# A change to a kernel

A Trainium2 kernel in Tile. Each change is traced through the code before it is run; then its result is given, and at the end why.

## The reference

~~~python
import jax, jax.numpy as jnp
from jax import lax
import numpy as np
D_MODEL = 1024
BATCH = 1
SEQ = 512
DEPTH = 2
N_META = 16
N_A_LAYERS = DEPTH // 2
N_B_LAYERS = DEPTH - N_A_LAYERS
POOL_WINDOWS = (2, 4, 8, 16)
POOL_GROUP = D_MODEL // len(POOL_WINDOWS)
SB_HEADS = 16
SB_HEAD_DIM = D_MODEL // SB_HEADS
Q_BLOCK = 128
PEER_HEADS = 8
PEER_N_KEYS = 128
PEER_N_EXPERTS = PEER_N_KEYS * PEER_N_KEYS
PEER_TOPK = 16
PEER_QUERY_DIM = 256
PEER_HALF = PEER_QUERY_DIM // 2
PEER_CHUNK = 16
EPS = 1e-6
kernel_name = "yoco_pool_stickbreak_peer"
def rmsnorm(x, g):
    xf = x.astype(jnp.float32)
    y = xf * lax.rsqrt(jnp.mean(xf * xf, axis=-1, keepdims=True) + EPS)
    return (y * g.astype(jnp.float32)).astype(x.dtype)
def pool_mixer(h, w_pool, scale):
    L = h.shape[1]
    hf = h.astype(jnp.float32)
    pos = jnp.arange(L)
    outs = []
    for g, w in enumerate(POOL_WINDOWS):
        hg = hf[..., g * POOL_GROUP:(g + 1) * POOL_GROUP]
        c = jnp.cumsum(hg, axis=1)
        c_prev = jnp.pad(c, ((0, 0), (w, 0), (0, 0)))[:, :L]
        cnt = jnp.minimum(pos + 1, w).astype(jnp.float32)[None, :, None]
        pooled = ((c - c_prev) / cnt - hg).astype(h.dtype)
        outs.append(jnp.einsum('bsc,cd->bsd', pooled, w_pool[g]))
    return jnp.concatenate(outs, axis=-1) * scale
def stick_breaking(q, k, v):
    B, L, H, dh = q.shape
    pad = (-L) % Q_BLOCK
    Lp = L + pad
    nblk = Lp // Q_BLOCK
    pw = ((0, 0), (pad, 0), (0, 0), (0, 0))
    qb = jnp.pad(q, pw).reshape(B, nblk, Q_BLOCK, H, dh).transpose(1, 0, 3, 2, 4)
    kp = jnp.pad(k, pw).transpose(0, 2, 1, 3)
    vp = jnp.pad(v, pw).transpose(0, 2, 1, 3)
    key_pos = jnp.arange(Lp)
    key_real = key_pos >= pad
    scale = SB_HEAD_DIM ** -0.5
    def block(args):
        q_blk, i = args
        q_pos = i * Q_BLOCK + jnp.arange(Q_BLOCK)
        z = jnp.einsum('bhqd,bhkd->bhqk', q_blk, kp,
                       preferred_element_type=jnp.float32) * scale
        valid = (key_pos[None, :] < q_pos[:, None]) & key_real[None, :]
        log_keep = jnp.where(valid, jax.nn.log_sigmoid(-z), 0.0)
        after = lax.cumsum(log_keep, axis=3, reverse=True) - log_keep
        log_w = jax.nn.log_sigmoid(z) + after
        wgt = jnp.where(valid, jnp.exp(log_w), 0.0)
        return jnp.einsum('bhqk,bhkd->bqhd', wgt.astype(v.dtype), vp)
    out = lax.map(block, (qb, jnp.arange(nblk)))
    out = out.transpose(1, 0, 2, 3, 4).reshape(B, Lp, H * dh)
    return out[:, pad:]
def peer(h, w_query, sub_keys, u, v):
    B, L, D = h.shape
    nchunk = L // PEER_CHUNK
    hc = h.reshape(B, nchunk, PEER_CHUNK, D).transpose(1, 0, 2, 3)
    def chunk(hx):
        q = jnp.einsum('btd,dq->btq', hx, w_query).reshape(
            B, PEER_CHUNK, PEER_HEADS, 2, PEER_HALF)
        s = jnp.einsum('bthpc,hpnc->bthpn', q, sub_keys,
                       preferred_element_type=jnp.float32)
        top_s, top_i = lax.top_k(s, PEER_TOPK)
        cand_s = (top_s[..., 0, :, None] + top_s[..., 1, None, :]).reshape(
            B, PEER_CHUNK, PEER_HEADS, PEER_TOPK * PEER_TOPK)
        cand_i = (top_i[..., 0, :, None] * PEER_N_KEYS + top_i[..., 1, None, :]).reshape(
            B, PEER_CHUNK, PEER_HEADS, PEER_TOPK * PEER_TOPK)
        best_s, best_pos = lax.top_k(cand_s, PEER_TOPK)
        expert = jnp.take_along_axis(cand_i, best_pos, axis=-1)
        gate = jax.nn.softmax(best_s, axis=-1)
        u_sel = jnp.take(u, expert, axis=0)
        v_sel = jnp.take(v, expert, axis=0)
        act = jax.nn.gelu(jnp.einsum('btd,bthkd->bthk', hx, u_sel,
                                     preferred_element_type=jnp.float32), approximate=False)
        return jnp.einsum('bthk,bthkd->btd', (gate * act).astype(h.dtype), v_sel)
    y = lax.map(chunk, hc)
    return y.transpose(1, 0, 2, 3).reshape(B, L, D)
def setup_inputs(seed: int = 0) -> dict:
    key = jax.random.key(seed)
    ks = jax.random.split(key, 16)
    f = jnp.float32
    D = D_MODEL
    nrm = lambda k, shape, s: jax.random.normal(k, shape, f) * s
    return {
        "x": jax.random.normal(ks[0], (BATCH, SEQ, D), f),
        "meta_tokens": nrm(ks[1], (N_META, D), 1.0),
        "norm_mix": 1.0 + nrm(ks[2], (DEPTH, D), 0.02),
        "norm_ffn": 1.0 + nrm(ks[3], (DEPTH, D), 0.02),
        "pool_w": nrm(ks[4], (N_A_LAYERS, len(POOL_WINDOWS), POOL_GROUP, POOL_GROUP), POOL_GROUP ** -0.5),
        "pool_scale": 0.5 + nrm(ks[5], (N_A_LAYERS, D), 0.05),
        "kv_norm": 1.0 + nrm(ks[6], (D,), 0.02),
        "w_kv": nrm(ks[7], (D, 2 * D), D ** -0.5),
        "k_norm": 1.0 + nrm(ks[8], (SB_HEAD_DIM,), 0.02),
        "w_q": nrm(ks[9], (N_B_LAYERS, D, D), D ** -0.5),
        "q_norm": 1.0 + nrm(ks[10], (N_B_LAYERS, SB_HEAD_DIM), 0.02),
        "w_o": nrm(ks[11], (N_B_LAYERS, D, D), D ** -0.5),
        "peer_wq": nrm(ks[12], (DEPTH, D, PEER_HEADS * PEER_QUERY_DIM), D ** -0.5),
        "peer_keys": nrm(ks[13], (DEPTH, PEER_HEADS, 2, PEER_N_KEYS, PEER_HALF), PEER_HALF ** -0.5),
        "peer_u": nrm(ks[14], (DEPTH, PEER_N_EXPERTS, D), D ** -0.5),
        "peer_v": nrm(ks[15], (DEPTH, PEER_N_EXPERTS, D), 0.25),
    }
def reference(x, meta_tokens, norm_mix, norm_ffn, pool_w, pool_scale, kv_norm, w_kv, k_norm,
              w_q, q_norm, w_o, peer_wq, peer_keys, peer_u, peer_v):
    B = x.shape[0]
    meta = jnp.broadcast_to(meta_tokens[None].astype(x.dtype), (B, N_META, D_MODEL))
    h = jnp.concatenate([meta, x], axis=1)
    L = h.shape[1]
    k_sh = None
    v_sh = None
    for layer in range(DEPTH):
        hn = rmsnorm(h, norm_mix[layer])
        if layer < N_A_LAYERS:
            mix = pool_mixer(hn, pool_w[layer], pool_scale[layer])
        else:
            j = layer - N_A_LAYERS
            q = jnp.einsum('bld,de->ble', hn, w_q[j]).reshape(B, L, SB_HEADS, SB_HEAD_DIM)
            q = rmsnorm(q, q_norm[j])
            mix = jnp.einsum('ble,ed->bld', stick_breaking(q, k_sh, v_sh), w_o[j])
        h = h + mix
        h = h + peer(rmsnorm(h, norm_ffn[layer]), peer_wq[layer], peer_keys[layer],
                     peer_u[layer], peer_v[layer])
        if layer == N_A_LAYERS - 1:
            kv = jnp.einsum('bld,de->ble', rmsnorm(h, kv_norm), w_kv)
            k_sh = rmsnorm(kv[..., :D_MODEL].reshape(B, L, SB_HEADS, SB_HEAD_DIM), k_norm)
            v_sh = kv[..., D_MODEL:].reshape(B, L, SB_HEADS, SB_HEAD_DIM)
    return h[:, N_META:]
_drawn_inputs = setup_inputs
def setup_inputs(seed=0):
    import zlib
    import numpy as np
    out = dict(_drawn_inputs(seed))
    spreads = {}
    factors = {'norm_mix': 2.785, 'kv_norm': 3.449, 'k_norm': 6.424, 'q_norm': 6.15}
    for name, (base, spread) in spreads.items():
        noise = np.random.default_rng([zlib.crc32(name.encode()), seed]).standard_normal(out[name].shape)
        drawn = base * np.exp(spread * noise) if base else spread * noise
        out[name] = __import__('jax').numpy.asarray(drawn.astype(out[name].dtype))
    for name, factor in factors.items():
        out[name] = (out[name] * factor).astype(out[name].dtype)
    return out
~~~

## The kernel

This version passes the check below. Parts that the changes do not touch are left out, as marked.

~~~python
from contextlib import ExitStack
import concourse.bass as bass
import concourse.tile as tile
from concourse import mybir
from concourse._compat import with_exitstack
# ... lines 6 to 11 stand in the diff
AF = mybir.ActivationFunctionType
ALU = mybir.AluOpType
AX = mybir.AxisListType
PSUM = bass.MemoryType.PSUM
DRAM = bass.MemoryType.DRAM
P = 128
D = 1024
KC = D // P
S = 512
NT = S // P
NM = 16
H = 8
NK = 128
TK = 16
NE = NK * NK
AH = 16
DH = 64
# ... lines 29 to 34 stand in the diff
ALAG = 3
JG = 4
# ... lines 37 to 49 stand in the diff
    nc = tc.nc
    v, sc, pe, gp, sy = nc.vector, nc.scalar, nc.tensor, nc.gpsimd, nc.sync
    cp = ctx.enter_context(tc.tile_pool(name="cp", bufs=1, reuse_waits="tile"))
    dram = ctx.enter_context(tc.tile_pool(name="dram", bufs=1, reuse_waits="tile", space=DRAM))
    def const(shape, dt, name):
# ... lines 55 to 60 stand in the diff
    iota_b = const([P, TK], BF, "iota_b")
    own = const([P, AH], F32, "own")
    rr = const([P, H, NM], F32, "rr")
    gkv = const([P, KC], F32, "gkv")
    gmx = const([P, KC], F32, "gmx")
    mhalf = const([P, 8], F32, "mhalf")
    gp.memset(mhalf, -0.5)
    hx = [const([P, D], F32, f"hx{i}") for i in range(NT)]
    hm = const([P, D], F32, "hm")
    sy.dma_start(hm, meta)
    sy.dma_start(hx[0], x[0, :P, :])
    dense = [i for i in range(NT) if i not in GATHERED]
# ... lines 73 to 83 stand in the diff
    n_lo = const([P, KC, S + NM], F32R, "n_lo")
    def bcast_row(t, row):
        n = row.shape[-1]
        sy.dma_start(t, bass.AP(tensor=row.tensor, offset=row.offset, ap=[[0, P], [1, n]]))
    def rstd_of(pool, t, junk="junk"):
        junk = pool.tile([P, D], BF, name=junk)
        ss = pool.tile([P, 2], F32, name="ss")
        sc.activation(junk, t, AF.Square, accum_out=ss[:, 0:1])
        gp.tensor_scalar(ss[:, 1:2], ss[:, 0:1], 1.0 / D, EPS, ALU.mult, ALU.add)
        r = pool.tile([P, 1], F32, name="rstd")
        return r, gp.tensor_tensor(r, ss[:, 1:2], mhalf[:, :1], ALU.pow)
    def norm_split(pool, psp, i, t, gain=None, xn=None, dst=None, pt_name="pt", junk="junk"):
        hi, lo, c0, n = dst or (n_hi, n_lo, i * P, P if i < NT else NM)
# ... lines 97 to 99 left out
        if gain is None:
            v.tensor_scalar(xn, t, r, None, ALU.mult)
        else:
            v.scalar_tensor_tensor(xn, t, r, gain, ALU.mult, ALU.mult)
        for b in range(2):
            pt = psp.tile([P, 4, P], F32, name=pt_name, bufs=2)
            for k in range(4):
                kk = 4 * b + k
                pe.transpose(pt[:, k, :n], xn[:n, kk * P:(kk + 1) * P], ident[:n, :n])
            hs = hi[:, 4 * b:4 * b + 4, c0:c0 + n]
            sc.activation(hs, pt[:, :, :n], AF.Copy)
            v.tensor_sub(lo[:, 4 * b:4 * b + 4, c0:c0 + n], pt[:, :, :n], hs.bitcast(F32))
        return ready
    def mm3(ps, whi, wlo, xhi, xlo, kc):
        for k in range(kc):
            pe.matmul(ps, whi(k), xhi(k), start=k == 0, stop=False)
            pe.matmul(ps, whi(k), xlo(k), start=False, stop=False)
            last = pe.matmul(ps, wlo(k), xhi(k), start=False, stop=k == kc - 1)
        return last
    def pool_mixer(gain, normed):
        with tc.tile_pool(name="pm", bufs=1, reuse_waits="tile") as s1, \
                tc.tile_pool(name="pm2", bufs=2, reuse_waits="tile") as sp, \
                tc.tile_pool(name="pmps", bufs=2, reuse_waits="tile", space=PSUM) as psp:
            gt = s1.tile([P, KC], F32, name="gmix")
            sy.dma_start(gt, bass.AP(tensor=norm_mix.tensor, offset=norm_mix.offset, ap=[[1, P], [P, KC]]))
            iota_f = s1.tile([P, P], F32, name="iota_f")
# ... lines 126 to 132 stand in the diff
                v.tensor_scalar(pj, pi, n, None, op)
                pf = s1.tile([P, 1], F32, name=name)
                v.tensor_copy(pf, pj)
                if name == "head":
                    for g in range(2):
                        v.tensor_scalar(own[:, 8 * g:8 * g + 8], iota_f[:, :8], pf, None, ALU.is_equal)
                else:
                    v.tensor_scalar(rr, iota_f[:, :NM].unsqueeze(1).to_broadcast([P, H, NM]), pf, None,
                                    ALU.is_equal)
            pw = s1.tile([P, 4, 2, 256], F32, name="pw")
            sy.dma_start(pw, pool_w[0].rearrange("g (c p) d -> p g c d", p=P))
            scale = s1.tile([P, D], F32, name="pscale")
            bcast_row(scale, pool_scale[0])
            for i in range(1, NT):
                sy.dma_start(hx[i], x[0, i * P:(i + 1) * P, :])
            bcast_row(gain, norm_ffn[0])
            for t, src in ((gkv, kv_norm), (gmx, norm_mix[1])):
                sy.dma_start(t, bass.AP(tensor=src.tensor, offset=src.offset, ap=[[1, P], [P, KC]]))
            def band(name, n, cols, shift):
                b = s1.tile([P, 4, cols], F32, name=name)
                for gi in range(4):
                    w = 2 << gi
                    gp.memset(b[:n, gi], 1.0 / w)
                    gp.affine_select(out=b[:n, gi], in_=b[:n, gi], pattern=[[-1, cols]], compare_op=ALU.is_ge,
                                     fill=0.0, base=w - 1 - shift, channel_multiplier=1)
                return b
            def causal(b, n, cols):
                gp.affine_select(out=b[:n], in_=b[:n], pattern=[[0, 4], [1, cols]], compare_op=ALU.is_ge,
                                 fill=0.0, base=0, channel_multiplier=-1)
                v.tensor_sub(b[:n], b[:n], ident[:n, :cols].unsqueeze(1).to_broadcast([n, 4, cols]))
            first = s1.tile([P, 4, NM], F32, name="first")
# ... lines 164 to 182 left out
            def pre(i):
                t = hm if i == NT else hx[i]
                r, _ = rstd_of(sp, t)
                xms[i] = sp.tile([P, D], F32, name="xm", bufs=NT + 1)
                v.tensor_scalar(xms[i], t, r, None, ALU.mult)
            def mixed(i, t, before_i):
# ... lines 189 to 191 left out
                for b in range(2):
                    pt = psp.tile([P, 4, P], F32, name="pp")
                    for k in range(4):
                        kk = 4 * b + k
                        ks = slice(kk * P, (kk + 1) * P)
                        now = main if i < NT else first
                        pe.matmul(pt[:, k, :n], xn[:n, ks], now[:n, kk // 2, :], start=True, stop=prev is None,
                                  skip_group_check=True)
                        if prev is not None:
                            m = NM if i == 0 else P
                            before = tail_m if i == 0 else tail
                            pe.matmul(pt[:, k, :NM], prev[:m, ks], before[:m, kk // 2, :], start=False, stop=True,
                                      skip_group_check=True)
                    if i < NT:
                        sc.activation(pooled[:, 4 * b:4 * b + 4], pt, AF.Copy)
                    else:
                        sc.activation(pooled[:, 4 * b:4 * b + 4].rearrange("p k (h t) -> p k h t", t=NM),
                                      pt[:, :, :NM].unsqueeze(2).to_broadcast([P, 4, H, NM]), AF.Copy)
                for half in range(2):
                    ps = psp.tile([P, 512], F32, name="pmix")
                    for gg in range(2):
                        gi = 2 * half + gg
                        for c in range(2):
                            pe.matmul(ps[:, gg * 256:(gg + 1) * 256], pooled[:, 2 * gi + c, :], pw[:, gi, c, :],
                                      start=c == 0, stop=c == 1)
                    cs = slice(half * 512, (half + 1) * 512)
                    v.tensor_add(t[:, cs], t[:, cs], ps)
            def normalized(i):
                norm_split(sp, psp, i, hm if i == NT else hx[i], gain, normed.get(i))
            pre(NT)
            pre(0)
            clear_gates(0, 0, 6)
            fold()
            for i in range(1, NT):
                pre(i)
                clear_gates(0, i, 6)
            mixed(NT, hm, None)
            clear_gates(0, 4, 6)
            mixed(0, hx[0], NT)
            clear_gates(0, 5, 6)
            mixed(1, hx[1], 0)
            normalized(NT)
            normalized(0)
            for i in range(2, NT):
                mixed(i, hx[i], i - 1)
                normalized(i - 1)
    def peer(layer, with_meta, gain, hn_nat, kp, up, finish):
        gathered = list(GATHERED)
        gout = gouts[layer]
        aout = [dram.tile([P, ND], F32, name=f"aout{layer}_{j}") for j in range(NK)]
        SM = S + NM if with_meta else S
        hi, lo = n_hi, n_lo
        with ExitStack() as cl:
            psu = cl.enter_context(tc.tile_pool(name="psu", bufs=2, reuse_waits="tile", space=PSUM))
            gr = cl.enter_context(tc.tile_pool(name="gr", bufs=1, reuse_waits="tile"))
            vmark, amark, pmark, todo = [], [], [], []
            def load_w(src):
                w = up.tile([P, KC, P], F32, name="w32", bufs=W32)
                sy.dma_start(w, src)
                whi = up.tile([P, KC, P], F32R, name="w_hi", bufs=2)
                wlo = up.tile([P, KC, P], F32R, name="w_lo", bufs=2)
                amark.append(sc.activation(whi, w, AF.Copy))
                vmark.append(v.tensor_sub(wlo, w, whi.bitcast(F32)))
                return w, whi, wlo
            ahead = {}
            def drained(g):
                while True:
                    try:
                        next(g)
                    except StopIteration as e:
                        return e.value
            def weight(key, following=None):
                for kk in (key, following):
                    if kk is not None and kk not in ahead:
                        src = peer_ut if kk[0] == "u" else peer_wq
                        ahead[kk] = load_w(src[layer, kk[1]])
                return ahead.pop(key)
            def u_parts(j, spill, following=None):
                w, whi, wlo = weight(("u", j), following)
                ps = psu.tile([P, S], F32, name="psu")
                n = 0
                for k in range(KC):
                    for a, b, st, en in ((whi, hi, k == 0, False), (whi, lo, False, False),
                                         (wlo, hi, False, k == KC - 1)):
                        m = pe.matmul(ps[:, :ND], a[:, k, :], b[:, k, :ND], start=st, stop=en)
                        n += 1
                        if n == 3 * KC:
                            pmark.append(m)
                        elif n * UPARTS % (3 * KC) == 0:
                            yield
                ac = up.tile([P, ND], F32, name="ac", bufs=FRONT + 2)
                sc.activation(ac, ps[:, :ND], AF.Gelu)
                if spill:
                    sc.dma_start(aout[j], ac)
                return ac
            def u_step(j, spill, following=None):
                return drained(u_parts(j, spill, following))
            to_scatter = []
# ... lines 290 to 304 stand in the diff
                                  reason="gates")
            def scatter(count):
                for _ in range(min(count, len(to_scatter))):
                    h, n, at, gate = to_scatter.pop(0)
                    x = gp.indirect_dma_start(out=gout, out_offset=bass.IndirectOffsetOnAxis(ap=at, axis=0),
                                              in_=gate, in_offset=None, compute_op=ALU.add)
                    if issued:
                        after(x, issued[0], sync=False)
                    issued.append(x)
                    earlier = placed[n, h - 1] if h else cleared[layer]
                    for e in earlier:
                        after(x, e)
                    tc.declare_no_dep(x.ins, group=f"gates{layer}", keep=[e.ins for e in earlier],
                                      reason="one head's slots of a token are distinct experts")
                    tc.add_to_no_dep_group(f"gates{layer}", x.ins)
                    placed.setdefault((n, h), []).append(x)
            def gather_rows(i, h, i1, i2, gate, ns, acc, first):
                ef = gr.tile([P, TK], F32, name="ef", bufs=2)
                v.tensor_scalar(ef, i1, float(NK), float(layer * NE), ALU.mult, ALU.add)
                ei = gr.tile([P, TK], I32, name=f"ei{i}_{h}")
                v.tensor_add(ei, ef, i2)
                todo.extend((i, ei[:, q:q + 1], gate[:, q:q + 1], acc, first and q == 0) for q in range(ns))
            def row_steps():
                flight = []
                def fetch():
                    item = todo.pop(0)
                    row = gr.tile([P, 2 * D], F32, name="row", bufs=NROW)
                    x = gp.indirect_dma_start(out=row, out_offset=None, in_=peer_uv,
# ... lines 333 to 337 left out
                while todo or flight:
# ... lines 339 to 341 left out
                    row, i, _, gate, acc, first = flight.pop(0)
# ... lines 343 to 351 left out
                    wt = gr.tile([P, 1], F32, name="gwt", bufs=2)
# ... lines 353 to 360 left out
            def row_step():
                if not stepping:
                    if not todo:
                        return False
                    stepping.append(row_steps())
                if next(stepping[0], 0):
                    return True
                stepping.clear()
                return row_step()
            with ExitStack() as c1:
                tp = c1.enter_context(tc.tile_pool(name="tp", bufs=1, reuse_waits="tile"))
                ps1 = c1.enter_context(tc.tile_pool(name="ps1", bufs=2, reuse_waits="tile", space=PSUM))
# ... lines 373 to 382 left out
                def select(tmp, outp, tag, tvi, tii, nh):
# ... lines 384 to 403 left out
                    v.scalar_tensor_tensor(a, shifted(3), 2.0, s4, ALU.subtract, ALU.max)
                    v.scalar_tensor_tensor(a, shifted(2), 8.0, a, ALU.subtract, ALU.max)
                    v.scalar_tensor_tensor(a, shifted(1), 24.0, a, ALU.subtract, ALU.max)
                    v.tensor_scalar(u, a, 2.0, 48.0, ALU.mult, ALU.add)
                    v.tensor_scalar(w, a, 4.0, 32.0, ALU.mult, ALU.add)
                    v.tensor_tensor(u, u, w, ALU.min)
                    v.tensor_scalar(w, a, 8.0, 16.0, ALU.mult, ALU.add)
                    v.tensor_tensor(u, u, w, ALU.min)
                    v.scalar_tensor_tensor(u, a, 16.0, u, ALU.mult, ALU.min)
                    vmark.append(v.tensor_sub(b, bp, u))
                    tib = tmp.tile([P, nh, 2, TK], BF, name=f"tib{nh}")
                    v.tensor_copy(tib, tii)
                    for half, sel in ((0, a), (1, b)):
                        oh = tmp.tile([P, ns, TK], BF, name=f"oh{nh}")
                        v.tensor_tensor(oh, iota_b.unsqueeze(1).to_broadcast([P, ns, TK]),
                                        sel.unsqueeze(2).to_broadcast([P, ns, TK]), ALU.is_equal)
                        o4 = oh.rearrange("p (h s) a -> p h s a", h=nh)
                        v.tensor_tensor(o4, o4, tib[:, :, half, :].unsqueeze(2).to_broadcast([P, nh, TK, TK]),
                                        ALU.mult)
                        ir = tmp.tile([P, ns], F32, name=f"i{half}_{nh}", bufs=2)
                        v.tensor_reduce(ir, oh, AX.X, ALU.add)
                        res.append(ir)
                    b3 = bv.rearrange("p (h s) -> p h s", h=nh)
                    dd, gate = st("dd"), outp.tile([P, ns], F32, name=f"{tag}gate")
                    v.tensor_tensor(dd.rearrange("p (h s) -> p h s", h=nh), b3,
                                    b3[:, :, 0:1].to_broadcast([P, nh, TK]), ALU.subtract)
                    sc.activation(dd, dd, AF.Exp)
                    sm = tmp.tile([P, NT], F32, name="sm")[:, :nh]
                    v.tensor_reduce(sm, dd.rearrange("p (h s) -> p h s", h=nh), AX.X, ALU.add)
                    v.reciprocal(sm, sm)
                    v.tensor_tensor(gate.rearrange("p (h s) -> p h s", h=nh),
# ... lines 435 to 440 stand in the diff
                with ExitStack() as cq:
                    qp = cq.enter_context(tc.tile_pool(name="qp", bufs=1, reuse_waits="tile"))
                    keys = qp.tile([P, 2 * H, NK], F32, name="keys")
                    sy.dma_start(keys, peer_keys[layer])
                    if with_meta:
                        zq = qp.tile([P, 2 * H, H, NM], F32, name="zq")
                        psq = cq.enter_context(tc.tile_pool(name="psq", bufs=2, reuse_waits="tile", space=PSUM))
                        gp.memset(zq, 0.0)
                    plan = []
                    nu = 0
                    for _ in range(LEAD[layer]):
                        plan.append(("u", nu))
                        nu += 1
                    for h in range(H):
                        plan += [("w", 2 * h), ("w", 2 * h + 1)]
                        td += WQ_DVE
                        tu += WQ_PE[layer]
                        while tu < td and h > 0:
                            plan.append(("u", nu))
                            nu += 1
                            tu += ucost
                    plan.append(("u", nu))
                    plan.reverse()
                    while plan[-1][0] == "u":
                        u_step(plan.pop()[1], True, plan[-1])
                        j0 += 1
                    norm_split(gr, ps1, NT - 1, hx[NT - 1], gain, hn_nat[NT - 1], pt_name="ps1", junk="prod")
                    ym = kp.tile([P, D], F32, name="gain") if with_meta else None
                    for h in range(H):
                        qts = []
                        for pp in range(2):
# ... lines 472 to 475 left out
                            if with_meta:
# ... lines 477 to 483 left out
                                sc.activation(qt[:, :half], ps[:, :half], AF.Copy)
                                sc.activation(qt[:, half:], ps2[:, :S - half], AF.Copy)
                                sc.activation(zq[:, hp, h, :], ps2[:, S - half:], AF.Copy)
                            else:
                                mm3(ps, lambda k: whi[:, k, :], lambda k: wlo[:, k, :],
                                    lambda k: hi[:, k, :S], lambda k: lo[:, k, :S], KC)
                                sc.activation(qt, ps, AF.Copy)
                            qts.append(qt)
                        tv = qp.tile([P, NT, 2, TK], F32, name="tv", bufs=2)
                        ti = qp.tile([P, NT, 2, TK], U32, name="ti", bufs=2)
                        for i2 in range(0, NT, 2):
                            pss = ps1.tile([P, 2, 2, NK], F32, name="ps1")
                            for ii in range(2):
                                for pp in range(2):
                                    pe.matmul(pss[:, ii, pp, :], qts[pp][:, (i2 + ii) * P:(i2 + ii + 1) * P],
                                              keys[:, 2 * h + pp, :], start=True, stop=True)
                            s = qp.tile([P, 2, 2, NK], F32, name="s", bufs=3)
                            sc.activation(s, pss, AF.Copy)
                            for ii in range(2):
                                for pp in range(2):
                                    top16(qp, s[:, ii, pp, :], NK, tv[:, i2 + ii, pp, :], ti[:, i2 + ii, pp, :])
                        while len(plan) > 1 and plan[-1][0] == "u":
                            u_step(plan.pop()[1], True, plan[-1])
# ... lines 507 to 513 stand in the diff
                    if with_meta:
                        pss = ps1.tile([P, 2, 2, NK], F32, name="ps1")
                        for pp in range(2):
                            for h in range(H):
                                pe.matmul(pss[:, 0, pp, :], zq[:, 2 * h + pp].rearrange("p g t -> p (g t)"),
                                          keys[:, 2 * h + pp, :], start=h == 0, stop=h == H - 1)
                        s = qp.tile([P, 2, 2, NK], F32, name="s", bufs=3)
                        sc.activation(s[:, 0], pss[:, 0], AF.Copy)
                        for pp in range(2):
# ... lines 523 to 544 stand in the diff
                order += [("u", j) for j in late[:FRONT]]
                for q in range(max(len(late) + 1 - FRONT, len(early), len(late))):
                    if q + FRONT < len(late):
                        order.append(("u", late[q + FRONT]))
                    if q < len(early):
                        order.append(("v", early[q]))
                    if q < len(late):
                        order.append(("v", late[q]))
                vs = [j for k, j in order if k == "v"]
                kept = {}
                def v_step(j):
                    r0 = layer * NE + j * NK
                    v32 = vp.tile([P, D], F32, name="v32", bufs=V32)
                    sy.dma_start(v32, peer_uv[r0:r0 + NK, D:])
                    if j in kept:
                        ac = kept.pop(j)
                    else:
                        ac = vp.tile([P, ND], F32, name="ac2", bufs=3)
# ... lines 563 to 571 stand in the diff
                    vlo = vp.tile([P, D], F32R, name="v_lo")
# ... lines 573 to 579 stand in the diff
                    vmark.append(v.tensor_sub(wlo, wt, whi.bitcast(F32)))
                    def weighted(n):
                        ts = slice(n * P, (n + 1) * P)
                        for wp, vq, st, en in ((whi, vhi, j == vs[0], False), (whi, vlo, False, False),
                                               (wlo, vhi, False, j == vs[-1])):
                            for half in range(2):
                                pe.matmul(y[n][half], wp[:, ts], vq[:, half * 512:(half + 1) * 512],
                                          start=st, stop=en)
                    return weighted
                def added(n):
                    i = dense[n]
                    for half in range(2):
                        cs = slice(half * 512, (half + 1) * 512)
                        v.tensor_add(hx[i][:, cs], hx[i][:, cs], y[n][half])
                        finish(i, cs)
                last = []
                for kind, j in order:
                    if kind == "u":
                        kept[j] = u_step(j, False)
                    else:
                        weighted = v_step(j)
                        if j in vs[-2:]:
                            last.append(weighted)
                        else:
                            for n in range(nd):
                                weighted(n)
                    tu += ucost
                    while tr < tu and row_step():
                        tr += ROW_PERIOD[layer] / 8
                while row_step():
                    pass
# ... lines 611 to 618 left out
            if with_meta:
                rps = cl.enter_context(tc.tile_pool(name="rps", bufs=1, reuse_waits="tile", space=PSUM))
# ... lines 621 to 627 left out
    def attention():
        with ExitStack() as ca:
            kvp = ca.enter_context(tc.tile_pool(name="kvp", bufs=1, reuse_waits="tile", side="right"))
# ... lines 631 to 636 left out
            with tc.tile_pool(name="kvc", bufs=1, reuse_waits="tile") as s1, \
                    tc.tile_pool(name="kvw", bufs=2, reuse_waits="tile") as sp, \
                    tc.tile_pool(name="kvps", bufs=4, reuse_waits="tile", space=PSUM) as psp:
# ... lines 640 to 685 left out
                def place(i, c, kn, which):
                    pt = psp.tile([P, 4, P], F32, name="pt", bufs=2)
                    with tc.issue_after(marks[-1].ins):
                        for q in range(2):
                            pe.transpose(pt[:, q, :], kn[:, q * P:(q + 1) * P], ident)
                    prs = slice(2 * c, 2 * c + 2)
                    cols = slice(i * P, (i + 1) * P)
                    if which == "q":
                        sc.activation(qt[:, prs, cols], pt[:, :2], AF.Copy, scale=gq)
                    elif i == NT:
                        sc.activation(kzm[:, prs, :], pt[:, :2], AF.Copy, scale=gk)
                    else:
                        v.tensor_scalar(kz[DH:, prs, 1, cols], pt[DH:, :2], gk[DH:], None, ALU.mult)
                        sc.activation(kz[:DH, prs, 0, cols], pt[:DH, :2], AF.Copy, scale=gk[:DH])
                waiting = []
                for c in range(D // CW):
                    for which, src, g, n in (("k", w_kv, gkv, NT + 1), ("q", w_q[0], gmx, NT)):
                        w = chunks.pop((which, c), None) or load_chunk(src, c, g)
                        for i in order + [NT] * (n > NT):
                            waiting.append((i, c, head_normed(i, c, project(i, w), which), which))
                            if len(waiting) > KLAG:
                                place(*waiting.pop(0))
                for c in range(D // CW):
                    w = load_chunk(w_kv, D // CW + c, gkv)
                    cs = slice(c * CW, (c + 1) * CW)
                    for i in range(NT + 1):
                        ps = project(i, w)
                        if waiting:
                            place(*waiting.pop(0))
# ... lines 715 to 722 left out
            with tc.tile_pool(name="at", bufs=3, reuse_waits="tile") as sp, tc.tile_pool(name="atc", bufs=1) as s1, \
                    tc.tile_pool(name="atps", bufs=5, reuse_waits="tile", space=PSUM) as psz, \
                    tc.tile_pool(name="atpo", bufs=2, reuse_waits="tile", space=PSUM) as pso, \
                    tc.tile_pool(name="atpm", bufs=1, reuse_waits="tile", space=PSUM) as psm:
                ntri = s1.tile([P, P], F32, name="ntri")
                gp.memset(ntri, -1.0)
                gp.affine_select(out=ntri, in_=ntri, pattern=[[-1, P]], compare_op=ALU.is_ge, fill=0.0,
                                 base=0, channel_multiplier=1)
# ... lines 731 to 736 left out
                gp.affine_select(out=negm, in_=negm, pattern=[[1, P]], compare_op=ALU.is_ge, fill=-1.0e30,
                                 base=-1, channel_multiplier=-1)
# ... lines 739 to 824 left out
                with tc.issue_after(tables.ins):
                    units = [(pr, kb, a) for pr in range(KC) for kb in range(NT - 1, -1, -1) for a in range(2)]
                    waiting, later = [], []
                    n = 0
                    while n < len(units) or waiting or later:
                        if n < len(units):
                            mark, *rest = scores(*units[n])
                            waiting.append((*units[n], *rest))
                        with tc.issue_after(mark.ins):
                            if len(waiting) > ALAG or (waiting and n >= len(units)):
                                u = waiting.pop(0)
# ... lines 836 to 840 left out
                            while later and later[0][0] <= n:
                                _, f, pr = later.pop(0)
                                f(pr)
                        n += 1
    def attention_out(gain, normed):
        with tc.tile_pool(name="wo", bufs=2, reuse_waits="tile", side="right") as sp, \
                tc.tile_pool(name="wops", bufs=4, reuse_waits="tile", space=PSUM) as psp:
# ... lines 848 to 876 left out
    with tc.tile_pool(name="k0", bufs=1, reuse_waits="tile") as k0, \
            tc.tile_pool(name="up", bufs=1, reuse_waits="tile") as up:
# ... lines 879 to 883 left out
    with tc.tile_pool(name="k1", bufs=1, reuse_waits="tile") as k1, \
            tc.tile_pool(name="up", bufs=1, reuse_waits="tile") as up:
# ... lines 886 to 890 left out
def kernel(x, meta_tokens, norm_mix, norm_ffn, pool_w, pool_scale, kv_norm, w_kv, k_norm,
# ... lines 892 to 895 left out
    ins = dict(
# ... lines 897 to 907 left out
    for name, a in ins.items():
        a = np.ascontiguousarray(a)
        arrays[f"in_{name}_dram"] = a
        args.append(nc.dram_tensor(f"in_{name}_dram", a.shape, mybir.dt.from_np(a.dtype),
# ... lines 912 to 917 left out
~~~

## The check

Each version is built for the chip and then run in the instruction-level simulator with its race detector on. The run must end, and the outputs must be finite and agree with the reference within bounds. A version can fail by a data race, a semaphore race, a deadlock, NaN or inf, wrong values, a read of memory that it has not written, or a refusal by the build. The simulator fills memory that was never written with NaN and refuses most reads of bytes that still belong to an earlier tile. Tile gives a tile its slot at its first write; tiles of one tag take their slots in the order in which the code first writes them, while other ready work may be reordered; a deadlock over slots is found when the kernel is built.

## Change 1, to the kernel above

~~~diff
--- before.py
+++ after.py
@@ -6,6 +6,7 @@
 from concourse.masks import make_identity
 F32 = mybir.dt.float32
 F32R = mybir.dt.float32r
+F16 = mybir.dt.float16
 BF = mybir.dt.bfloat16
 I32 = mybir.dt.int32
 U32 = mybir.dt.uint32
@@ -29,6 +30,11 @@
 EPS = 1e-6
 LOWEST = -3.0e38
 NCAND = 80
+GSCALE = 32768.0
+TB = 32
+BUILT = 1
+TG = 4
+GLAG = 2
 FRONT = 3
 UPARTS = 4
 KLAG = 3
@@ -37,13 +43,14 @@
 NROW = 4
 W32 = 3
 V32 = 3
-ROW_PERIOD = (12.0, 13.0)
-WQ_DVE = 27.5
+ROW_PERIOD = (12.0, 13.5)
+ROWS_A = 2
+WQ_DVE = 33.0
 WQ_PE = (15.5, 14.5)
 GATHERED = (3,)
 LEAD = (2, 2)
-EARLY = 122
-SCATTER_A = 27
+EARLY = 118
+SCATTER_A = 17
 @with_exitstack
 def trunk_kernel(ctx: ExitStack, tc: tile.TileContext, x, meta, norm_mix, norm_ffn, pool_w, pool_scale,
                  kv_norm, w_kv, k_norm, w_q, q_norm, w_o, peer_wq, peer_keys, peer_ut, peer_uv, out):
@@ -55,6 +62,7 @@
         return cp.tile(shape, dt, name=name)
     ident = const([P, P], F32, "ident")
     make_identity(nc, ident)
+    iota_x = const([P, P, TG], F16, "iota_x")
     tok = const([P, NT], F32, "tok")
     zero = const([P, 512], F32, "zero")
     gp.memset(zero, 0.0)
@@ -73,11 +81,14 @@
     nd = len(dense)
     assert dense == list(range(nd))
     ND = nd * P
-    gouts = [dram.tile([P * NK * ND, 1], F32, name=f"gout{layer}") for layer in range(2)]
+    NB = P // TB
+    NS = nd - BUILT
+    gbuilt = [dram.tile([P, BUILT * NB, NK, TB], F32, name=f"gbuilt{layer}") for layer in range(2)]
+    gouts = [dram.tile([P * NS * NB * NK * TB, 1], F32, name=f"gout{layer}") for layer in range(2)]
     cleared = [[], []]
     def clear_gates(layer, part, parts):
         g = gouts[layer].rearrange("(p c f) o -> p c (f o)", p=P, f=512)
-        n = NK * ND // 512 // parts
+        n = NK * NS * P // 512 // parts
         cleared[layer].append(sc.dma_start(g[:, part * n:(part + 1) * n, :],
                                            zero.unsqueeze(1).to_broadcast([P, n, 512])))
     n_hi = const([P, KC, S + NM], F32R, "n_hi")
@@ -126,7 +137,15 @@
             gp.iota(iota_f, pattern=[[1, P]], base=0, channel_multiplier=0, allow_small_or_imprecise_dtypes=True)
             pi = s1.tile([P, 1], I32, name="pi")
             gp.iota(pi, pattern=[[0, 1]], base=0, channel_multiplier=1)
-            gp.iota(tok, pattern=[[P, NT]], base=0, channel_multiplier=1, allow_small_or_imprecise_dtypes=True)
+            v.tensor_copy(iota_x, iota_f.unsqueeze(2).to_broadcast([P, P, TG]))
+            blk = s1.tile([P, 1], I32, name="blk")
+            v.tensor_scalar(blk, pi, TB.bit_length() - 1, None, ALU.logical_shift_right)
+            at0 = s1.tile([P, 2], F32, name="at0")
+            v.tensor_copy(at0[:, 0:1], blk)
+            v.tensor_copy(at0[:, 1:2], pi)
+            v.scalar_tensor_tensor(tok[:, 0:1], at0[:, 0:1], float(NK * TB - TB), at0[:, 1:2], ALU.mult, ALU.add)
+            for n in range(1, NS):
+                v.tensor_scalar(tok[:, n:n + 1], tok[:, 0:1], float(n * NB * NK * TB), None, ALU.add)
             v.tensor_copy(iota_b, iota_f[:, :TK])
             for op, n, name in ((ALU.logical_shift_right, 4, "head"), (ALU.bitwise_and, NM - 1, "slot")):
                 pj = s1.tile([P, 1], I32, name=f"{name}_i")
@@ -290,15 +309,16 @@
             placed = {}
             issued = []
             def gates_out(h, i1, i2, gate):
-                ef = gr.tile([P, nd, TK], F32, name="gf", bufs=2)
-                at = gr.tile([P, nd * TK], I32, name=f"at{h}")
-                ds = slice(0, nd * TK)
-                v.scalar_tensor_tensor(ef, i1[:, ds].rearrange("p (n q) -> p n q", q=TK), float(ND),
-                                       tok[:, :nd].unsqueeze(2).to_broadcast([P, nd, TK]), ALU.mult, ALU.add)
-                v.scalar_tensor_tensor(at, i2[:, ds], float(NK * ND), ef.rearrange("p n q -> p (n q)"),
+                ds = slice(BUILT * TK, nd * TK)
+                ef = gr.tile([P, NS, TK], F32, name="gf", bufs=2)
+                at = gr.tile([P, NS * TK], I32, name=f"at{h}")
+                v.scalar_tensor_tensor(ef, i1[:, ds].rearrange("p (n q) -> p n q", q=TK), float(TB),
+                                       tok[:, :NS].unsqueeze(2).to_broadcast([P, NS, TK]), ALU.mult, ALU.add)
+                v.scalar_tensor_tensor(at, i2[:, ds], float(NS * NB * NK * TB), ef.rearrange("p n q -> p (n q)"),
                                        ALU.mult, ALU.add)
-                to_scatter.extend((h, n, at[:, n * TK + q:n * TK + q + 1], gate[:, n * TK + q:n * TK + q + 1])
-                                  for n in range(nd) for q in range(TK))
+                to_scatter.extend((h, n, at[:, n * TK + q:n * TK + q + 1],
+                                   gate[:, (BUILT + n) * TK + q:(BUILT + n) * TK + q + 1])
+                                  for n in range(NS) for q in range(TK))
             def after(x, y, sync=True):
                 kind = mybir.DependencyClass.Sync if sync else mybir.DependencyClass.NoSync
                 tc.add_manual_dep(x.ins, y.ins.name, mybir.DependencyInfo(kind, mybir.DependencyReason.DATA),
@@ -435,6 +455,7 @@
                                     dd.rearrange("p (h s) -> p h s", h=nh),
                                     sm.unsqueeze(2).to_broadcast([P, nh, TK]), ALU.mult)
                     return (*res, gate)
+                picked = [gr.tile([P, BUILT, H * TK], F32, name=f"picked{q}") for q in range(3)]
                 ucost = 0.0098 * ND + 0.15
                 td = tu = 0.0
                 j0 = 0
@@ -507,7 +528,12 @@
                             j0 += 1
                         i1, i2, gate = select(qp, gr, f"h{h}", tv, ti, NT)
                         gates_out(h, i1, i2, gate)
+                        for dst, src in zip(picked, (i1, i2, gate)):
+                            v.tensor_copy(dst[:, :, h * TK:(h + 1) * TK],
+                                          src[:, :BUILT * TK].rearrange("p (n q) -> p n q", q=TK))
                         scatter(SCATTER_A)
+                        for _ in range(4 * ROWS_A):
+                            row_step()
                         for i in gathered:
                             of = slice(i * TK, (i + 1) * TK)
                             gather_rows(i, h, i1[:, of], i2[:, of], gate[:, of], TK, hx[i], False)
@@ -523,22 +549,76 @@
                             top16(qp, s[:, 0, pp, :], NK, tvm[:, 0, pp, :], tim[:, 0, pp, :])
                         i1, i2, gate = select(qp, gr, "gm", tvm, tim, 1)
                         gather_rows(NT, 0, i1, i2, gate, TK, ym, True)
+                gb = c1.enter_context(tc.tile_pool(name="gb", bufs=1, reuse_waits="tile"))
+                def build_gates(n, i1, i2, gate):
+                    pt = ps1.tile([P, 4, P], F32, name="ps1")
+                    for q, t in enumerate((i1, i2, gate)):
+                        pe.transpose(pt[:, q, :], t, ident)
+                    sl = gb.tile([P, 4, P], F16, name="sl", bufs=2)
+                    sc.activation(sl[:, :2], pt[:, :2], AF.Copy)
+                    sc.activation(sl[:, 2], pt[:, 2], AF.Copy, scale=GSCALE)
+                    gf = gb.tile([P, P], F32, name="gf")
+                    v.tensor_copy(gf, sl[:, 2])
+                    v.scalar_tensor_tensor(sl[:, 3], pt[:, 2], GSCALE, gf, ALU.mult, ALU.subtract)
+                    stages = {}
+                    def place(t0, ab):
+                        tb = t0 // TB
+                        if tb not in stages:
+                            stages[tb] = gb.tile([P, NK, TB], F32, name="stage", bufs=2)
+                        stage = stages[tb]
+                        pg = ps1.tile([P, TG, NK], F32, name="pg")
+                        with tc.issue_after(pmark[-1].ins):
+                            for q in range(TG):
+                                pe.matmul(pg[:, q, :], ab[:, 0, :, q], ab[:, 1, :, q], start=True, stop=False)
+                                pe.matmul(pg[:, q, :], ab[:, 0, :, q], ab[:, 2, :, q], start=False, stop=True)
+                        o = t0 % TB
+                        with tc.issue_after(amark[-1].ins):
+                            sc.activation(stage[:, :, o:o + TG].rearrange("p j t -> p t j"), pg, AF.Copy,
+                                          scale=1.0 / GSCALE)
+                        if o + TG == TB:
+                            sc.dma_start(gbuilt[layer][:, n * NB + tb], stage)
+                    waiting = []
+                    for t0 in range(0, P, TG):
+                        ab = gb.tile([P, 3, NK, TG], F16, name="ab", bufs=GLAG + 1)
+                        e1 = gb.tile([P, NK, TG], F16, name="e1", bufs=2)
+                        def col(q):
+                            return sl[:, q, t0:t0 + TG].unsqueeze(1).to_broadcast([P, NK, TG])
+                        v.tensor_tensor(ab[:, 0], iota_x, col(1), ALU.is_equal)
+                        v.tensor_tensor(e1, iota_x, col(0), ALU.is_equal)
+                        v.tensor_tensor(ab[:, 1], e1, col(2), ALU.mult)
+                        vmark.append(v.tensor_tensor(ab[:, 2], e1, col(3), ALU.mult))
+                        waiting.append((t0, ab))
+                        if len(waiting) > GLAG:
+                            place(*waiting.pop(0))
+                        yield
+                    for wq in waiting:
+                        place(*wq)
+                def gate_stream():
+                    for n in range(BUILT):
+                        yield from build_gates(n, *(t[:, n, :] for t in picked))
                 left = len(to_scatter)
                 first = j0
+                blocks = gate_stream()
                 tu = tr = 0.0
+                n = 0
                 while j0 < EARLY:
-                    u_step(j0, True, ("u", j0 + 1))
+                    for _ in u_parts(j0, True, ("u", j0 + 1)):
+                        n += 1
+                        if n % 3 == 0:
+                            next(blocks, None)
                     j0 += 1
                     scatter(left * (j0 - first) // (EARLY - first) - (left - len(to_scatter)))
                     tu += ucost
                     while tr < tu and row_step():
                         tr += ROW_PERIOD[layer] / 8
+                for _ in blocks:
+                    pass
                 scatter(len(to_scatter))
                 tr = tu
             with tc.tile_pool(name="vp", bufs=2, reuse_waits="tile") as vp, tc.tile_pool(name="psv", bufs=1, space=PSUM) as psv:
                 y = [[psv.tile([P, 512], F32, name=f"y{n}_{half}") for half in range(2)] for n in range(nd)]
                 gts = {}
-                gates = gout.rearrange("(p j t) o -> p j (t o)", p=P, j=NK)
+                gates = gout.rearrange("(p b j t) o -> p b j (t o)", p=P, j=NK, t=TB)
                 order = []
                 late = list(range(j0, NK))
                 early = list(range(j0))
@@ -563,9 +643,11 @@
                         sy.dma_start(ac, aout[j])
                     jg = j // JG
                     if jg not in gts:
-                        gts[jg] = vp.tile([P, JG, ND], F32, name="gt", bufs=3)
-                        x = sy.dma_start(gts[jg], gates[:, jg * JG:(jg + 1) * JG, :])
-                        for n in range(nd):
+                        gts[jg] = vp.tile([P, nd * NB, JG, TB], F32, name="gt", bufs=3)
+                        js = slice(jg * JG, (jg + 1) * JG)
+                        sy.dma_start(gts[jg][:, :BUILT * NB], gbuilt[layer][:, :, js, :])
+                        x = sy.dma_start(gts[jg][:, BUILT * NB:], gates[:, :, js, :])
+                        for n in range(NS):
                             for e in placed[n, H - 1]:
                                 after(x, e)
                     vhi = vp.tile([P, D], F32R, name="v_hi")
@@ -573,7 +655,8 @@
                     amark.append(sc.activation(vhi, v32, AF.Copy))
                     vmark.append(v.tensor_sub(vlo, v32, vhi.bitcast(F32)))
                     wt = vp.tile([P, ND], F32, name="wt")
-                    v.tensor_mul(wt, ac, gts[jg][:, j % JG, :])
+                    v.tensor_mul(wt.rearrange("p (b t) -> p b t", t=TB), ac.rearrange("p (b t) -> p b t", t=TB),
+                                 gts[jg][:, :, j % JG, :])
                     whi = vp.tile([P, ND], F32R, name="wt_hi")
                     wlo = vp.tile([P, ND], F32R, name="wt_lo")
                     sc.activation(whi, wt, AF.Copy)
~~~

### Trace

1. Hunks in order.
 - F16 alias; constants GSCALE=32768, TB=32, BUILT=1, TG=4, GLAG=2; schedule numbers ROW_PERIOD, ROWS_A, WQ_DVE, EARLY=118, SCATTER_A=17.
 - New constant tile `iota_x` [128,128,4] F16.
 - DRAM: new `gbuilt` [128,4,128,32] per layer; `gouts` resized to `P * NS * NB * NK * TB`; `clear_gates` uses `NK * NS * P`.
 - pool_mixer: `iota_x` filled, `tok` rebuilt from `blk` and `pi`.
 - `gates_out`: offsets for NS=2 scattered token tiles only.
 - `picked` tiles in `gr`, copied per head; extra `row_step` calls.
 - Pool `gb`: `sl`, `gf`, `stage`, `ab`, `e1`; PSUM tag `pg` in `ps1`; DMA into `gbuilt`.
 - EARLY loop interleaves `gate_stream`.
 - V phase: `gt` becomes [128,12,4,32], loaded by two DMAs; `wt` multiply viewed by 32-token blocks.

2. Constants. nd=3 from `GATHERED = (3,)`, ND=384, NB=128//32=4, NS=3-1=2. `gouts` holds 128·2·4·128·32 = 4,194,304 elements, that is 32,768 per p. The view in `v_step`, `"(p b j t) o -> p b j (t o)"` with j=128 and t=32, gives b=8. Sizes agree.

3. Clearing. `g = gouts[layer].rearrange("(p c f) o -> p c (f o)", p=P, f=512)` gives c = 32768/512 = 64. `n = NK * NS * P // 512 // parts`: 128·2·128 = 32768, //512 = 64, //parts. The calls for layer 0 are `clear_gates(0, 0, 6)`, then `clear_gates(0, i, 6)` for i=1,2,3, then `clear_gates(0, 4, 6)` and `clear_gates(0, 5, 6)`. With parts=6, n = 64//6 = 10.
 - part 0 writes c 0..9.
 - part 3 writes c 30..39.
 - part 5 writes c 50..59.
 Is the count right in the old code? There it was 128·384//512 = 96, 96//6 = 16, and the last part wrote 80..95, which is everything. Now c 60..63 receive no zeros. The part numbers 0 to 5 are all accounted for, and no hunk changes these calls. A remainder of 4·512 = 2048 elements per p is left.

4. Which gates lie there? Within one p, an element is b·4096 + j·32 + t. The offset 60·512 = 30720 = 7·4096 + 2048, so the hole is b=7, j=64..127, t=0..31. That is the second scattered tile (n=1), token block 3 (tokens 96..127), with i1 from 64 to 127, for all 128 values of i2.

5. Does something else write those bytes? The scatter is `compute_op=ALU.add`, with one element per offset. It touches only selected experts: 8·16 = 128 slots per token out of 16,384. The Trainium skill's DMA page says an accumulate reads its destination and then writes it, so even those elements start from the unwritten content. The rest of the hole is never written. `gbuilt` is a separate tile and does not cover it.

6. Is the hole read? `sy.dma_start(gts[jg][:, BUILT * NB:], gates[:, :, js, :])` reads all 8 blocks for js = 4·jg..4·jg+3. The first V steps, with early j from 0, read j 0..3 in full and are clean. From jg=16 on (j=64), block b=7 is read from never-written DRAM. `v.tensor_mul(wt..., ac..., gts[jg][:, :, j % JG, :])` multiplies it into columns 352..383 of `wt`. Memory never written is NaN, so the gate load reads NaN there. The tail groups also come interleaved, since `late` starts at 118 (or just above), so a late V step can meet it earlier still.

7. Offsets of the scatter. `tok[:, 0:1]` = blk·(4096−32) + p = blk·4096 + (p mod 32). Adding i1·32 and i2·(2·4·128·32 = 32768) gives p=i2, j=i1. The next tile adds 4·128·32 = 16384 = four blocks. The largest value is below 4.2 million, under 2^24, so the fp32 arithmetic is exact. This closes.

8. Built gates. `picked` column h·16+q holds head h; eight heads fill 128 columns before `gate_stream` starts. The transposes give slots on partitions and tokens along the free dimension. `ab[:, 0]` compares with col(1)=i2 and is the stationary operand, so PSUM partition = i2; `ab[:, 1]` and `ab[:, 2]` come from i1 and give the columns. This agrees with step 7's p=i2, j=i1. Gate·32768 is at most 32768, inside fp16 range, and indices up to 127 are exact. Each q closes its group before the next `start=True` in the bank, so the bit clearing described on the Trainium skill's PSUM page damages nothing. `pg` is [P,4,128] F32 = 2 KiB, one bank.

9. Generator trips. t0 = 0,4,..,124 makes 32 trips. `place` starts at the third with t0=0, and the last two are flushed after the loop. Stage tb is sent out when o+4 = 32, at t0=28, 60, 92, 124, so all four blocks of `gbuilt` are written. `for _ in blocks` finishes them before V loads. `pmark[-1]` exists because LEAD=2 u steps came earlier. The writes and reads of `gbuilt` are tile accesses.

10. Space. `ab` 3 KiB·3, `stage` 16 KiB·2, `e1` 1 KiB·2 and `gf`, `sl` are opened after `cq` closes. Neither the SBUF total nor the PSUM total during `psq` can be formed, since those lines are left out; psu 2 + ps1 2 + pg 2 leaves 2 banks.

11. Ordering of scatter and load: `placed[n, H - 1]` exists for n=0,1, and later scatters wait on `cleared[layer]`, so no race appears. Layer 1's clear calls are left out; layer 0 already decides.

12. Weighing. The hole in step 3 exists on every schedule: 64 chunks split by 6 leave 4 uncleared, and the V phase reads them. The cause is an unwritten read in DRAM, but memory is NaN-filled, so the expected symptom is NaN at the gate load. The read-of-unwritten label is the near alternative. The forecast is failure by NaN in layer 0.

Verdict before the run: it produces NaN or inf (chance of passing: 3 in 100).

### Result

The version produced NaN or inf.

~~~text
NonfiniteError: gout0_85 has 16384 nan elements, 12.5%
~~~

## Trying a fix

Step 3 found the fault. `gout0_85` is layer 0's `gouts`; one `gt` load reads 128·8·4·32 = 131,072 elements, and block b=7 holds 16,384 of them, the message's 12.5%. `clear_gates` must split all 64 chunks for any `parts`, covering left-out calls too.

~~~diff
--- before.py
+++ after.py
@@ -89,7 +89,8 @@
     def clear_gates(layer, part, parts):
         g = gouts[layer].rearrange("(p c f) o -> p c (f o)", p=P, f=512)
-        n = NK * NS * P // 512 // parts
-        cleared[layer].append(sc.dma_start(g[:, part * n:(part + 1) * n, :],
-                                           zero.unsqueeze(1).to_broadcast([P, n, 512])))
+        total = NK * NS * P // 512
+        lo, hi = part * total // parts, (part + 1) * total // parts
+        cleared[layer].append(sc.dma_start(g[:, lo:hi, :],
+                                           zero.unsqueeze(1).to_broadcast([P, hi - lo, 512])))
     n_hi = const([P, KC, S + NM], F32R, "n_hi")
     n_lo = const([P, KC, S + NM], F32R, "n_lo")
~~~

Six parts now start at 0, 10, 21, 32, 42 and 53 and end at 64, so the chunks are covered once, without overlap. The DMA count and the waits on `cleared[layer]` stay, and no SBUF or PSUM is added. The first NaN may have hidden wrong values in the built gates or a race in the V phase; the offsets and axes recounted in steps 7 and 8 hold, so a pass is likely. Chance of passing: 90 in 100.

The patched version passed the check.

The run confirms that clearing all 64 chunks is enough to pass; the patched version was not run on a chip. The patch cures the fault and gives up nothing of the change: only the part bounds move, so that each of layer 0's six parts holds 10 or 11 chunks, and the number of clears stays. The layer 0 calls could be mended instead, with a count of parts that divides 64. Layer 1's calls are left out, so their parts cannot be traced here; that the new bounds cover that buffer rests on the run that passed.

## Why change 1 failed

The rule that decides is the floor division in `clear_gates`: equal parts cover a buffer only when `parts` divides its chunk count. Before the change the count was 96, and 96 // 6 = 16 left no remainder; that divisibility alone protected the lines.

A chip would be harmed too (not run): the hole keeps whatever HBM held. The Trainium skill's DMA page says an accumulate reads its destination, so selected gates start from stale data, and unselected ones enter `wt` directly.

The trace in hindsight. The forecast was right, by the real cause. Steps 3 and 4 decided it, and recounted, both hold. Step 11 is loose where it says that later scatters wait on `cleared[layer]`: by `earlier = placed[n, h - 1] if h else cleared[layer]` the scatters of head 0 wait on the clears directly, and each later head waits on them only through the scatters of the head before it. The result settles that the never-written DRAM is reported as NaN and not as a refused read, the doubt of step 12. The patched version settles the space question of step 10 as far as the check goes, since it adds no tile. It does not show whether layer 1's left-out clear calls were at fault before, since the new bounds apply to them as well.

To carry over. When a change resizes a buffer that is cleared in equal parts by floor division, recompute the division for each call and confirm that parts times part size still covers the whole buffer.
